# A change to a kernel

A Trainium2 kernel in Tile. Each change is traced through the code before it is run; then its result is given, and at the end why.

## The inputs

From the reference program:

~~~python
D_MODEL = 1024
BATCH = 1
SEQ = 512
DEPTH = 2
CHUNK = 64
QBLK = 128
POOL_WIDTH = D_MODEL
POOL_GROUPS = 4
POOL_GROUP = POOL_WIDTH // POOL_GROUPS
POOL_WINDOWS = (2, 4, 8, 16)
DIFF_QK_DIM = 128
DIFF_V_DIM = 2 * DIFF_QK_DIM
DIFF_HEADS = D_MODEL // DIFF_V_DIM
DIFF_QK_WIDTH = DIFF_HEADS * 2 * DIFF_QK_DIM
DIFF_V_WIDTH = DIFF_HEADS * DIFF_V_DIM
ROT_DIM = DIFF_QK_DIM // 4
ROPE_THETA = 500000.0
N_BRANCHES = 2
IN_WIDTH = POOL_WIDTH + 2 * DIFF_QK_WIDTH + DIFF_V_WIDTH + N_BRANCHES * D_MODEL
FFN_HIDDEN = -(-8 * D_MODEL // (3 * 256)) * 256
NORM_EPS = 1e-6
kernel_name = "hybrid_pool_diffattn_gated_block"
_drawn_inputs = setup_inputs
def setup_inputs(seed: int = 0) -> dict:
    key = jax.random.key(seed)
    ks = jax.random.split(key, 16)
    f32 = jnp.float32
    nrm = lambda k, shp, std: jax.random.normal(k, shp, f32) * std
    return {
        "x": jax.random.normal(ks[0], (BATCH, SEQ, D_MODEL), f32),
        "norm1_g": 1.0 + nrm(ks[1], (DEPTH, D_MODEL), 0.02),
        "w_in": nrm(ks[2], (DEPTH, D_MODEL, IN_WIDTH), D_MODEL ** -0.5),
        "q_norm_g": 1.0 + nrm(ks[3], (DEPTH, DIFF_QK_DIM), 0.02),
        "k_norm_g": 1.0 + nrm(ks[4], (DEPTH, DIFF_QK_DIM), 0.02),
        "lam_q1": nrm(ks[5], (DEPTH, DIFF_QK_DIM), 0.1),
        "lam_k1": nrm(ks[6], (DEPTH, DIFF_QK_DIM), 0.1),
        "lam_q2": nrm(ks[7], (DEPTH, DIFF_QK_DIM), 0.1),
        "lam_k2": nrm(ks[8], (DEPTH, DIFF_QK_DIM), 0.1),
        "subln_g": 1.0 + nrm(ks[9], (DEPTH, DIFF_V_DIM), 0.02),
        "pool_w": nrm(ks[10], (DEPTH, POOL_GROUPS, POOL_GROUP, POOL_GROUP), POOL_GROUP ** -0.5),
        "pool_scale": 1.0 + nrm(ks[11], (DEPTH, POOL_WIDTH), 0.02),
        "w_out": nrm(ks[12], (DEPTH, D_MODEL, D_MODEL), D_MODEL ** -0.5),
        "norm2_g": 1.0 + nrm(ks[13], (DEPTH, D_MODEL), 0.02),
        "w_ffn_in": nrm(ks[14], (DEPTH, D_MODEL, 2 * FFN_HIDDEN), D_MODEL ** -0.5),
        "w_ffn_out": nrm(ks[15], (DEPTH, FFN_HIDDEN, D_MODEL), FFN_HIDDEN ** -0.5),
    }
def setup_inputs(seed=0):
    import zlib
    import numpy as np
    out = dict(_drawn_inputs(seed))
    spreads = {}
    factors = {'q_norm_g': 6.743,
     'k_norm_g': 6.864,
     'lam_k2': 4.866,
     'subln_g': 5.255,
     'pool_scale': 4.975,
     'norm2_g': 3.154}
    for name, (base, spread) in spreads.items():
        noise = np.random.default_rng([zlib.crc32(name.encode()), seed]).standard_normal(out[name].shape)
        drawn = base * np.exp(spread * noise) if base else spread * noise
        out[name] = __import__('jax').numpy.asarray(drawn.astype(out[name].dtype))
    for name, factor in factors.items():
        out[name] = (out[name] * factor).astype(out[name].dtype)
    return out
~~~

## The kernel

This version passes the check below. Parts that the changes do not touch are left out, as marked.

~~~python
import heapq
import math
from contextlib import ExitStack
import concourse.bass as bass
import concourse.tile as tile
from concourse import mybir
from concourse.masks import make_identity
from concourse._compat import with_exitstack
F32 = mybir.dt.float32
F32R = mybir.dt.float32r
BF16 = mybir.dt.bfloat16
AF = mybir.ActivationFunctionType
ALU = mybir.AluOpType
AX = mybir.AxisListType
PSUM = bass.MemoryType.PSUM
P = 128
D = 1024
S = 512
L = 2
NT = S // P
KD = D // P
QK = 128
VD = 256
CHUNK = 64
ROT = 32
HALF = ROT // 2
THETA = 500000.0
FF = 2816
EPS = 1e-6
WINDOWS = (2, 4, 8, 16)
MASKED = -3.0e38
RAWS, SPLITS = 7, 6
WARM = 8
GROUPS = (0, 4, 8, 12, 16)
PRODUCTS = (1, 4, 5, 6, 2, 7, 3)
LOADS = {1: (0, 0), 4: (1, 4), 5: (1, 0), 2: (0, 4)}
UNITS = {(0, 2): [(-1, 0)], (0, 7): [(-1, 1)], (0, 3): [(-1, 2)], (1, 1): [(-1, 3)],
         (1, 7): [(0, 0)], (1, 3): [(0, 1)], (2, 1): [(0, 2)], (2, 4): [(0, 3)],
         (2, 7): [(1, 0)], (2, 3): [(1, 1)], (3, 1): [(1, 2)], (3, 4): [(1, 3)],
         (3, 7): [(2, 0)], (3, 3): [(2, 1)], (4, 1): [(2, 2)], (4, 7): [(2, 3)]}
ODD = 20
HIDDEN_AT = {ODD: ("m",), 0: ("mj", "u"), 4: ("pr", "m"), 8: ("mj", "u"), 12: ("pr", "m"), 16: ("mj", "u")}
R_QG, R_LAM = 0, 256
ORDER = (3, 2, 1, 0)
SCORE_WAIT, PROB_WAIT, AV_WAIT, NORM_WAIT, MERGE_WAIT = 33600, 25200, 11400, 15000, 15000
QK_AWAY, SCORE_AWAY, PROB_AWAY, AV_AWAY, MERGE_AWAY = 28000, 26000, 32000, 18000, 24000
NORMED, ROTATED, JOINED, GATED, SUMMED, GATE = 7200, 2400, 2400, 4800, 9600, 2400
HIDDEN_DELAYS = (26000, 28000), (8000, 14000)
def weight_plan():
    plan = []
    def block(name, layer, cols, k0=0, k1=KD):
        for k in range(k0, k1, 2):
            plan.append((name, layer, (k, k + 1), cols))
    def span(*parts):
        return [c for a, n in parts for c in range(a, a + n)]
    def qk(j):
        return span((1024 + 256 * j, 256), (2048 + 256 * j, 256))
    def vg(j):
        return span((3072 + 256 * j, 256), (5120 + 256 * j, 256))
    def ug(j):
        return span((256 * j, 256), (4096 + 256 * j, 256))
    def gate_up(f):
        return span((P * f, 256), (FF + P * f, 256))
    for layer in range(L):
        for i, j in enumerate(ORDER):
            block("w_in", layer, qk(j))
            if i >= 2:
                for cb in range(2):
                    k = 2 * ORDER[i - 2]
                    block("w_out", layer, span((512 * cb, 512)), k, k + 2)
            block("w_in", layer, vg(j))
            if i:
                block("w_in", layer, ug(ORDER[i - 1]))
        block("w_in", layer, ug(ORDER[3]))
        ks = [2 * j + a for j in ORDER[2:] for a in range(2)]
        for d in range(4):
            plan.append(("w_out", layer, ks, span((P * d, P), (P * (d + 4), P))))
        for k in range(4):
            plan.append(("w_ffn_in", layer, (k, k + 4), gate_up(ODD)))
        def out(f0, pairs):
            for i in pairs:
                plan.append(("w_ffn_out", layer, range(f0, f0 + 4), span((256 * i, 256))))
        def quarter(f0, side, k0, h):
            plan.append(("w_ffn_in", layer, (k0 + 2 * h, k0 + 2 * h + 1), gate_up(f0 + 2 * side)))
        for g, f0 in enumerate(GROUPS):
            for n in PRODUCTS:
                for h in range(2 if n in LOADS else 0):
                    quarter(f0, *LOADS[n], h)
                for source, i in UNITS.get((g, n), ()):
                    if source < 0:
                        if not i % 2:
                            block("w_ffn_out", layer, span((256 * i, 512)), ODD, ODD + 2)
                    else:
                        out(GROUPS[source], (i,))
        out(GROUPS[-2], range(4))
        out(GROUPS[-1], range(4))
    return plan
# ... lines 98 to 108 left out
):
    nc = tc.nc
    const = ctx.enter_context(tc.tile_pool(name="const", bufs=1))
    sb = ctx.enter_context(tc.tile_pool(name="sb", bufs=1))
    ps = ctx.enter_context(tc.tile_pool(name="ps", bufs=1, space=PSUM))
    hbm = ctx.enter_context(tc.tile_pool(name="hbm", bufs=1, space=bass.MemoryType.DRAM))
    def mm_ps():
        return ps.tile([P, 512], F32, name="mm", tag="mm", bufs=8)
    s_ps = tr_ps = mm_ps
    const.tile([P, 32], F32, name="pad")
    ident = const.tile([P, P], F32, name="ident")
    tab = const.tile([P, 2 * NT * ROT + 4 * 16], F32, name="tab")
    mhalf = const.tile([P, 4], F32, name="mhalf")
    scale = const.tile([P, 3 * L * KD + 4 * L], F32, name="scale")
    lam_tile = const.tile([P, 3 * L], F32, name="lam")
    neglam = [lam_tile[:, i:i + 1] for i in range(L)]
    l2s = [lam_tile[:, L + 2 * i:L + 2 * i + 2] for i in range(L)]
    cos_t = tab[:, :NT * ROT].rearrange("p (t r) -> p t r", t=NT)
    sin_t = tab[:, NT * ROT:2 * NT * ROT].rearrange("p (t r) -> p t r", t=NT)
    inv_t = tab[:, 2 * NT * ROT:].rearrange("p (j c) -> p j c", j=4)
    for tag, width, bufs in (("ss", 1, 4), ("r", 4, 4), ("ss4", 4, 4), ("st", 2, 4), ("mx", 2, 4), ("rc", 2, 4), ("sso", 1, 4),
                             ("head", 16, 2), ("stats", 24, 2)):
        sb.tile([P, width], F32, name=tag, tag=tag, bufs=bufs)
    sb.tile([P, 4, 4, ROT], F32, name="m12", tag="m12")
    halves = [sb.tile([P, 2, S], F32, name=f"res{i}", tag=f"res{i}") for i in range(KD // 2)]
    res = [halves[d // 2][:, d % 2, :] for d in range(KD)]
    lams = [sb.tile([P, 2, 2, QK], F32, name="lv", tag="up", bufs=2) for i in range(L)]
    sb.tile([P, 16 + S], F32, name="us", tag="us", bufs=2)
    def spread(row):
        return row.partition_broadcast(P)
    rotary, rms_rows = {}, {}
    def gain_column(layer, i):
        k = 3 * L * KD + 4 * layer + i
        return scale[:, k:k + 1]
    def head_gains(layer):
        g = sb.tile([P, 2, S], F32, name="hg", tag="hg")
        rms_rows[layer] = g[:, 1, :]
        cs, sn = rotary[layer] = [g[:, 0, i * VD:(i + 1) * VD].rearrange("p (a t r) -> p a t r", a=2, t=NT) for i in range(2)]
        row = sb.tile([P, 2, ROT], F32, name="gr", tag="m12")
        for a in range(2):
            nc.sync.dma_start(row[:, a, :], spread(rows[layer][R_QG + QK * a:R_QG + QK * a + ROT]))
        for a in range(2):
            def times(to, table, gains):
                nc.gpsimd.tensor_tensor(to, table, gains.unsqueeze(1).broadcast_to(list(table.shape)), op=ALU.mult)
# ... lines 153 to 158 left out
    def lambdas():
        for layer in range(L):
            lam_init = 0.8 - 0.6 * math.exp(-0.3 * layer)
            lv, nl = lams[layer], neglam[layer]
            lp = sb.tile([P, 2, QK], F32, name="lp", tag="qn", bufs=3)
            nc.vector.tensor_mul(lp, lv[:, :, 0, :], lv[:, :, 1, :])
            l2 = l2s[layer]
            nc.vector.tensor_reduce(l2, lp, axis=AX.X, op=ALU.add)
            nc.scalar.activation(l2, l2, AF.Exp)
            nc.vector.tensor_sub(nl, l2[:, 1:2], l2[:, 0:1])
            nc.vector.tensor_scalar_add(nl, nl, -lam_init)
    plan = weight_plan()
    at = [0]
    transfers = []
    def split(hi, lo, src):
        return nc.scalar.copy(hi, src), nc.vector.tensor_sub(lo, src, hi.bitcast(F32))
    def split_half(hi, lo, src):
        half = nc.scalar.activation(hi, src, AF.Copy, scale=0.5)
        return half, nc.vector.scalar_tensor_tensor(lo, src, 0.5, hi.bitcast(F32), op0=ALU.mult, op1=ALU.subtract)
    def loaded():
        i = at[0]
        at[0] += 1
        raw = sb.tile([P, 2, 512], F32, name="raw", tag="raw", bufs=RAWS)
        transfers.append(nc.sync.dma_start(raw.rearrange("p a b -> p (a b)"), wts[i]))
        return raw, i
    made = [None, None]
    def parts(raw, piece_no=None):
        hi = sb.tile([P, 2, 512], F32R, name="whi", tag="whi", bufs=SPLITS)
        lo = sb.tile([P, 2, 512], F32R, name="wlo", tag="wlo", bufs=SPLITS)
        if piece_no is None:
            made[:] = split(hi, lo, raw)
        else:
            nc.scalar.copy(hi, raw)
            made[0] = nc.scalar.activation(lo, raw, AF.Copy, scale=-1.0)
            nc.gpsimd.dma_start(lo.rearrange("p a b -> p (a b)"), wts[piece_no], accum_op=ALU.add)
        return hi, lo
    def rows_of(pair, n=2):
        hi, lo = (x.rearrange("p a b -> p (a b)").rearrange("p (k c) -> p k c", k=n) for x in pair)
        return [(hi[:, k, :], lo[:, k, :]) for k in range(n)]
    def piece(n=2, by_dma=False):
        raw, i = loaded()
        return rows_of(parts(raw, i if by_dma else None), n)
    def wblock(n):
        return [pair for _ in range(n // 2) for pair in piece()]
    clock = [0]
    waiting = []
    count = [0]
    running = [False]
    def later(delay, what):
        heapq.heappush(waiting, (clock[0] + delay, count[0], what))
        count[0] += 1
    def after(delay, what):
        if delay:
            later(delay, what)
        else:
            what()
    def run_due(done=None):
        if running[0]:
            return
        running[0] = True
        while waiting and (waiting[0][0] <= clock[0] if done is None else not done()):
            heapq.heappop(waiting)[2]()
        running[0] = False
        assert done is None or done()
    chain = [None]
    def chained():
        return tc.issue_after(chain[0].ins) if chain[0] is not None else ExitStack()
    def three(acc, a, b, start, stop):
        (ah, al), (bh, bl) = a, b
        check = dict(skip_group_check=True)
        nc.tensor.matmul(acc, lhsT=ah, rhs=bh, start=start, stop=False, **check)
        nc.tensor.matmul(acc, lhsT=ah, rhs=bl, start=False, stop=False, **check)
        last = nc.tensor.matmul(acc, lhsT=al, rhs=bh, start=False, stop=stop, **check)
        clock[0] += 3 * 512
        return last
    def in_turn(acc, pairs, start=True, stop=True):
        for i, (a, b) in enumerate(pairs):
            run_due()
            with chained() if not i else ExitStack():
                last = three(acc, a, b, start and not i, stop and i == len(pairs) - 1)
        chain[0] = last
    def product(acc, pairs):
        n = len(pairs)
        for i, ((ah, al), (bh, bl)) in enumerate(pairs):
            run_due()
            nc.tensor.matmul(acc, lhsT=ah, rhs=bh, start=i == 0, stop=False)
            nc.tensor.matmul(acc, lhsT=ah, rhs=bl, start=False, stop=False)
            last = nc.tensor.matmul(acc, lhsT=al, rhs=bh, start=False, stop=i == n - 1)
            clock[0] += 3 * acc.shape[-1]
        return last
    def transpose(dst, src):
        nc.tensor.transpose(dst, src, ident)
        clock[0] += 2 * P
    def turned(src, n, tag=None, bufs=1, near=None, wait=0):
        if near is None:
            near = sb.tile([P, n * P], F32, name="near", tag=tag, bufs=bufs)
        away = hbm.tile([P, n * P], F32, name="away", tag="away", bufs=8)
        nc.vector.transpose(near.rearrange("p (c k j) -> p k c j", c=4, k=n), src.rearrange("p (k c i) -> p k c i", k=n, c=4))
        nc.sync.dma_start(away, near)
        def back():
            for c in range(4):
                nc.sync.dma_start(
                    near[32 * c:32 * (c + 1), :].rearrange("i (q r) -> i q r", q=4),
                    away.rearrange("(q i) (c r) -> c i q r", q=4, c=4)[c])
        def back_behind():
            with tc.issue_after(transfers[-1].ins):
                back()
        if wait:
            later(wait, back_behind)
        else:
            back()
        return near.rearrange("p (q k j) -> p k q j", q=4, k=n)
    def squares_of(x):
        return x.rearrange("p k (q j) -> p k q j", q=4)
    def rsqrt_mean(ss, n, width, times=(1.0,), eps=None):
        r = sb.tile([P, width], F32, name="r", tag="r", bufs=4)
        part = width // len(times)
        for i, f in enumerate(times):
            cs = slice(i * part, (i + 1) * part)
            e = EPS / (f * f) if eps is None else eps[i]
            nc.vector.tensor_scalar(r[:, cs], ss[:, cs], 1.0 / (n * f * f), e, op0=ALU.mult, op1=ALU.add)
        nc.gpsimd.tensor_tensor(r, r, mhalf[:, :width], op=ALU.pow)
        return r
    def small(name, width=1):
        return sb.tile([P, width], F32, name=name, tag=name, bufs=4)
    ready = set()
    def need(*keys):
        run_due(lambda: all(k in ready for k in keys))
    def gain(i, k):
        return scale[:, L * KD + i * KD + k:L * KD + i * KD + k + 1]
    def new_xT():
        xh = sb.tile([P, KD, S], F32R, name="xh", tag="xh")
        xl = sb.tile([P, KD, S], F32R, name="xl", tag="xl")
        return xh, xl
    def pair(name, tag, n):
        return [sb.tile([P, n, S], F32R, name=name + part, tag=tag, bufs=2) for part in "hl"]
    def rotate(qn, t, layer):
        cs, sn = rotary[layer]
        both = sb.tile([P, 4, 4, ROT], F32, name="m12", tag="m12")
        def by(to, x, table):
            to, x = (v.rearrange("p (a h) r -> p a h r", a=2) for v in (to, x))
            nc.vector.tensor_mul(to, x, table.unsqueeze(2).broadcast_to(list(x.shape)))
        m1, m2 = both[:, 0], both[:, 1]
        by(m1, qn[:, :, :ROT], cs[:, :, t, :])
        for a in range(2):
            b = (1 - a) * HALF
            here = slice(a * HALF, (a + 1) * HALF)
            by(m2[:, :, here], qn[:, :, b:b + HALF], sn[:, :, t, here])
        nc.vector.tensor_add(qn[:, :, :ROT], m1, m2)
    def token(t):
        return slice(t * P, (t + 1) * P)
    nc.scalar.dma_start(scale, scales)
    cold = sb.tile([P, 512], BF16, name="cold", tag="mt", bufs=3)
    nc.vector.memset(cold, 0.0)
    loaded_table = sb.tile([P, 1], F32, name="table", tag="sso", bufs=4)
# ... lines 314 to 317 left out
    for _ in range(WARM):
        nc.tensor.matmul(warm, lhsT=cold[:, :P], rhs=cold, start=True, stop=True)
    xh, xl = new_xT()
    wraws = [sb.tile([P, 4, 512], F32, name="raw4", tag="qk", bufs=2) for _ in range(2)]
    first_acc = [tr_ps(), tr_ps(), s_ps(), s_ps()]
    squares = [None]
    ones = const.tile([P, 1], F32, name="ones")
    nc.vector.memset(ones, 1.0)
    stats = [None]
    folded = [None]
    def square_pair(src, n=2):
        sq = sb.tile([P, 2, S], F32, name="sq", tag="mj", bufs=2)
        if n == 1:
            nc.scalar.activation(sq, src[0], AF.Square)
        else:
            for a in range(2):
                nc.scalar.activation(sq[:, a, :], src[a], AF.Square)
        if squares[0] is None:
            squares[0] = sq
        else:
            nc.vector.tensor_add(squares[0], squares[0], sq)
    def token_stats(full, bank=mm_ps):
        st = sb.tile([P, 6, NT], F32, name="stats", tag="stats", bufs=2)
        stats[0] = st
        sq = sb.tile([P, S], F32, name="sq2", tag="ta", bufs=2)
        folded[0] = nc.vector.tensor_add(sq, squares[0][:, 0, :], squares[0][:, 1, :])
        squares[0] = None
        ss = bank()[:, :NT]
        for t in range(NT):
            nc.tensor.matmul(ss[:, t:t + 1], lhsT=sq[:, token(t)], rhs=ones, start=True, stop=True)
        nc.vector.tensor_scalar(st[:, 0, :], ss, 1.0 / D, EPS, op0=ALU.mult, op1=ALU.add)
        nc.gpsimd.tensor_tensor(st[:, 1, :], st[:, 0, :], mhalf, op=ALU.pow)
# ... lines 350 to 355 left out
    def first_step(i):
        xr = halves[i]
        wr = wraws[i // 2][:, i % 2 * 2:(i % 2 + 1) * 2, :]
        hi = sb.tile([P, 2, 512], F32R, name="whi", tag="whi", bufs=SPLITS)
        lo = sb.tile([P, 2, 512], F32R, name="wlo", tag="wlo", bufs=SPLITS)
        assert at[0] == i
        at[0] += 1
        for ks in (slice(0, 1), slice(1, 2)) if not i else (slice(0, 2),):
            for to, src in ((wr, wts), (xr, x_t)):
                nc.sync.dma_start(to[:, ks, :], src[i].rearrange("p (a s) -> p a s", a=2)[:, ks, :])
        for ks in ((slice(0, 1), slice(1, 2)) if not i else (slice(0, 2),)):
            with ExitStack() as behind:
                if ks.start:
                    behind.enter_context(tc.issue_after(made.ins))
                if i or ks.start:
                    split(hi[:, ks, :], lo[:, ks, :], wr[:, ks, :])
                else:
                    nc.scalar.copy(hi[:, 0, :], wr[:, 0, :])
# ... lines 374 to 386 left out
    def first_products(t, steps):
        for k, wh, wl in steps:
            ah, al = xh[:, k, token(t)], xl[:, k, token(t)]
            nc.tensor.matmul(first_acc[t], lhsT=ah, rhs=wh, start=not k, stop=False)
            nc.tensor.matmul(first_acc[t], lhsT=ah, rhs=wl, start=False, stop=False)
            nc.tensor.matmul(first_acc[t], lhsT=al, rhs=wh, start=False, stop=k == KD - 1)
            clock[0] += 3 * 512
    steps = [first_step(i) for i in range(KD // 2)]
    k, wh, wl = steps[0][0]
    for a, b in ((xh, wh), (xl, wh), (xh, wl)):
        for t in range(NT):
            nc.tensor.matmul(first_acc[t], lhsT=a[:, 0, token(t)], rhs=b, start=a is xh and b is wh, stop=False)
    clock[0] += 3 * NT * 512
    for step in steps[0][1:] + steps[1]:
        for t in range(NT):
            first_products(t, [step])
    nc.sync.dma_start(tab, tables)
    head_gains(0)
    def spread_rms(layer):
        row = tr_ps()
        for t in range(NT):
            transpose(row[:, token(t)], stats[0][:, 1, t:t + 1].broadcast_to([P, P]))
        nc.scalar.copy(rms_rows[layer], row)
    for layer in range(L):
        lam_init = 0.8 - 0.6 * math.exp(-0.3 * layer)
        if layer:
            head_gains(layer)
        later(81600, lambda layer=layer: spread_rms(layer))
        def x_tok(t):
            return [(xh[:, k, token(t)], xl[:, k, token(t)]) for k in range(KD)]
        def x_all(t0=0, t1=NT):
            return [(xh[:, k, t0 * P:t1 * P], xl[:, k, t0 * P:t1 * P]) for k in range(KD)]
        def cut(pairs, c0, c1):
            return [(h[:, c0:c1], l[:, c0:c1]) for h, l in pairs]
        def attention(j, before, then):
            if before is not None:
                need(*((layer, before, "s", t) for t in range(NT)))
            at_start = not layer and j == ORDER[0]
            roomy = layer and j == ORDER[0]
            norm_eps = {}
            qh, ql = pair("q", "qk", 4)
            mj = sb.tile([P, 2, S], F32, name="mj", tag="mj", bufs=2)
            def v_at(v, t):
                return v[:, t // 2, t % 2 * VD:(t % 2 + 1) * VD]
            def turn(t, qn):
                if at_start:
                    tp = tr_ps()
                    for h in range(4):
                        transpose(tp[:, h * P:(h + 1) * P], qn[:, h, :])
                    into, src = [x[:, :, token(t)] for x in (qh, ql)], tp.rearrange("p (h c) -> p h c", h=4)
                else:
                    into, src = [squares_of(x[:, :, token(t)]) for x in (qh, ql)], qn
                nc.scalar.activation(src[:, :2], src[:, :2], AF.Copy, scale=gain_column(layer, 0))
                split(*into, src)
                later(SCORE_WAIT if at_start else SCORE_AWAY, lambda: scores(t))
            def scores(t):
                width = (t + 1) * P
                pr = sb.tile([P, 2, S], F32, name="pr", tag="m" if at_start and t > 1 else "pr", bufs=2)
                prob = [pr[:, c, :width] for c in range(2)]
                st = small("st", 2)
                mx = small("mx", 2)
                for c in range(2):
                    sc = s_ps()
                    product(sc[:, :width], [(
                        (qh[:, c, token(t)], ql[:, c, token(t)]), (qh[:, 2 + c, :width], ql[:, 2 + c, :width]))])
                    nc.vector.memset(sc[:CHUNK, width - CHUNK:width], MASKED)
                    nc.vector.tensor_reduce(mx[:, c:c + 1], sc[:, :width], axis=AX.X, op=ALU.max, negate=True)
                    nc.scalar.activation(prob[c], sc[:, :width], AF.Exp, bias=mx[:, c:c + 1], accum_out=st[:, c:c + 1])
                norm_eps[j, t] = rc = small("rc", 2)
                def joined():
                    nc.vector.reciprocal(rc[:, 1:2], st[:, 1:2])
                    nc.vector.scalar_tensor_tensor(rc[:, 0:1], rc[:, 1:2], st[:, 0:1], neglam[layer], op0=ALU.mult, op1=ALU.mult)
                    nc.vector.scalar_tensor_tensor(prob[0], prob[1], rc[:, 0:1], prob[0], op0=ALU.mult, op1=ALU.add)
                    nc.scalar.activation(rc[:, 1:2], st[:, 0:1], AF.Square, scale=EPS ** 0.5 / (1.0 - lam_init))
                    if at_start:
                        later(PROB_WAIT + (4000 if t == NT - 1 else 0) - JOINED, lambda: turn_prob(t, prob[0]))
                    else:
                        near = turned(prob[0], t + 1, *(("ta", 2) if roomy else ()), near=None if roomy else prob[1])
                        later(PROB_AWAY - JOINED, lambda: turn_prob(t, near))
                    ready.add((layer, j, "s", t))
                after(JOINED, joined)
            def turn_prob(t, pr):
                if at_start:
                    tp = tr_ps()
                    for k in range(t + 1):
                        transpose(tp[:, token(k)], pr[:, token(k)])
                if at_start and t % 2:
                    ah, al = (sb.tile([P, S], F32R, name="a" + p, tag="u", bufs=2) for p in "hl")
                elif roomy and t % 2:
                    both = sb.tile([P, 2, S], F32R, name="a", tag="m", bufs=2)
                    ah, al = both[:, 0, :], both[:, 1, :]
                else:
                    ah, al = (sb.tile([P, S], F32R, name="a" + p, tag="a" + p) for p in "hl")
                width = (t + 1) * P
                if at_start:
                    split(ah[:, :width], al[:, :width], tp[:, :width])
                else:
                    split(*(squares_of(x[:, :width].rearrange("p (k c) -> p k c", c=P)) for x in (ah, al)), pr)
                later(AV_WAIT if at_start else AV_AWAY, lambda: weighted(t, ah, al))
            def weighted(t, ah, al):
                if (layer, j, "v", t) not in ready:
                    later(2400, lambda: weighted(t, ah, al))
                    return
                o = mm_ps()[:, :VD]
                product(o, [((ah[:, token(k)], al[:, token(k)]), (v_at(vh, k), v_at(vl, k))) for k in range(t + 1)])
                ss = small("sso")
                m = sb.tile([P, VD], F32, name="mt", tag="mt", bufs=3)
                nc.scalar.activation(m, o, AF.Square, accum_out=ss)
                r = rsqrt_mean(ss, VD, 1, (1.0 - lam_init,), [norm_eps[j, t][:, 1:2]])
                def gated():
                    nc.vector.scalar_tensor_tensor(m, o, r, tb[t // 2][:, t % 2, :], op0=ALU.mult, op1=ALU.mult)
                    ready.add((layer, j, "o", t))
                    if at_start:
                        later(MERGE_WAIT - GATED, lambda: turn_out(t, m))
                    else:
                        near = turned(m, 2, "mt", 3)
                        later(MERGE_AWAY - GATED, lambda: turn_out(t, near))
                after(GATED, gated)
            def turn_out(t, m):
                if at_start:
                    tp = tr_ps()
                    for a in range(2):
                        transpose(tp[:, a * P:(a + 1) * P], m[:, a * P:(a + 1) * P])
                    into, src = mj[:, :, token(t)], tp[:, :VD].rearrange("p (a c) -> p a c", a=2)
                else:
                    into, src = squares_of(mj[:, :, token(t)]), m
                for a in range(2):
                    nc.scalar.activation(into[:, a], src[:, a], AF.Copy, scale=gain_column(layer, 2 + a))
                ready.add((layer, j, "mj", t))
            if not at_start:
                w = wblock(KD)
            held = []
            def evicted(t, acc):
                qn = sb.tile([P, 4, QK], F32, name="qn", tag="qn", bufs=3)
                ss = small("ss4", 4)
                for h in range(4):
                    nc.scalar.activation(qn[:, h, :], acc[:, h * QK:(h + 1) * QK], AF.Square, accum_out=ss[:, h:h + 1])
                r = rsqrt_mean(ss, QK, 4, (QK ** -0.5, 1.0), [stats[0][:, i, t:t + 1] for i in (3, 4)])
                def normed():
                    for h in range(4):
                        nc.scalar.activation(qn[:, h, :], acc[:, h * QK:(h + 1) * QK], AF.Copy, scale=r[:, h:h + 1])
                    after(ROTATED, rotated)
                def rotated():
                    rotate(qn, t, layer)
                    tag = ("us", 2) if roomy and t % 2 else ("qn", 3)
                    near = qn if at_start else turned(qn.rearrange("p h c -> p (h c)"), 4, *tag)
                    later((17400 + 5700 * t if at_start else QK_AWAY) - NORMED - ROTATED, lambda: turn(t, near))
                after(NORMED, normed)
            for t in range(NT):
                if at_start:
                    acc = first_acc[t]
                    first_products(t, steps[2])
                    if t == 1:
                        token_stats(True)
                        evicted(*held.pop())
                    first_products(t, steps[3])
                    if not t:
                        held.append((t, acc))
                        continue
                else:
                    acc = mm_ps()
                    product(acc, list(zip(x_tok(t), w)))
                    if layer and j == ORDER[0] and t < 2:
                        held.append((t, acc))
                        if not t:
                            continue
                        token_stats(True, s_ps)
                        evicted(*held.pop(0))
                evicted(t, acc)
                if t == 1 and then is not None:
                    then()
            if before is not None:
                need(*((layer, before, "o", t) for t in range(NT)))
            vh, vl = pair("v", "v", 2)
            tb = [sb.tile([P, 2, VD], F32, name="tb", tag="tb", bufs=2) for _ in range(2)]
            with tc.issue_after(folded[0].ins) if at_start else ExitStack():
                w = wblock(KD)
            if at_start:
                with tc.issue_after(transfers[-1].ins):
                    for i in range(L):
                        nc.sync.dma_start(lams[i].rearrange("p a b c -> p (a b c)"), spread(rows[i][R_LAM:R_LAM + 4 * QK]))
            for t in range(NT):
                acc = mm_ps()
                product(acc, list(zip(x_tok(t), w)))
# ... lines 571 to 576 left out
                ready.add((layer, j, "v", t))
                if at_start and t == 1:
                    lambdas()
            return mj
        def pool_weights(j):
            raw = sb.tile([P, 2, VD], F32, name="pwr", tag="raw", bufs=RAWS)
            nc.scalar.dma_start(raw.rearrange("p a b -> p (a b)"), pool_w[layer, j])
            both = sb.tile([P, 2, 2, VD], F32R, name="pw", tag="pw")
            hi, lo = both[:, 0], both[:, 1]
            split(hi, lo, raw)
            return [(hi[:, a, :], lo[:, a, :]) for a in range(2)]
        def windowed(j, c, acc, uh, ul):
            window = WINDOWS[j]
            up = sb.tile([P, 16 + S], F32, name="up", tag="up", bufs=2)
# ... lines 591 to 593 left out
            while step < window:
                cur = sb.tile([P, 16 + S], F32, name="us", tag="us", bufs=2)
# ... lines 596 to 598 left out
            head = sb.tile([P, 16], F32, name="head", tag="head", bufs=2)
# ... lines 600 to 603 left out
            def rounded():
                split(uh[:, c, :], ul[:, c, :], prev[:, 16:])
                ready.add((layer, j, "u", c))
            after(SUMMED, rounded)
        def merged(j, mj, mh, ml):
# ... lines 609 to 616 left out
            for c in range(2):
                acc = mm_ps()
                product(acc, list(zip(cut(w, VD + c * P, VD + (c + 1) * P), x_all())))
                ta = sb.tile([P, S], F32, name="ta", tag="ta", bufs=2)
                nc.vector.tensor_mul(ta, acc, rms_rows[layer])
                gates.append(ta)
                def bent(c=c, ta=ta):
                    nc.scalar.activation(ta, ta, AF.Tanh, scale=0.5)
                    ready.add((layer, j, "g", c))
                after(GATE, bent)
            need(*((layer, j, "mj", t) for t in range(NT)), *((layer, j, x, c) for x in "ug" for c in range(2)))
            for c in range(2):
                y = mm_ps()
                product(y, list(zip(cut(pw, c * P, (c + 1) * P), [(uh[:, a, :], ul[:, a, :]) for a in range(2)])))
                ta = gates[c]
                k = KD * layer + 2 * j + c
                nc.vector.scalar_tensor_tensor(ta, ta, 1.0, y, op0=ALU.add, op1=ALU.mult)
                nc.vector.scalar_tensor_tensor(ta, ta, scale[:, k:k + 1], mj[:, c, :], op0=ALU.mult, op1=ALU.add)
                split_half(mh[:, c, :], ml[:, c, :], ta)
        def add_out(d, acc, cs=slice(0, S)):
            return nc.vector.tensor_add(res[d][:, cs], acc, res[d][:, cs])
        def cols(pairs, i):
            return cut(pairs, i * P, (i + 1) * P)
        class Sets:
            def __init__(self):
                self.xh, self.xl = new_xT()
                self.raw = []
                self.made = {}
            def put(self, i):
                g = [gain(2 * layer + 1, d) for d in (i, i + 4)]
                raw = sb.tile([P, 2, S], F32, name="xg", tag=("u", "pr")[i // 2], bufs=2)
                self.raw.append(raw)
                for a in range(2):
                    nc.scalar.activation(raw[:, a, :], res[i + 4 * a], AF.Copy, scale=g[a])
                hi, lo = ([x[:, i, :], x[:, i + 4, :]] for x in (self.xh, self.xl))
                for a in range(2):
                    split(hi[a], lo[a], raw[:, a, :])
                square_pair([res[i], res[i + 4]])
            def sums(self):
                t1 = [sb.tile([P, 4, VD], F32R, name="xt" + p, tag="v", bufs=2) for p in "hl"]
                two = [sb.tile([P, 2, 4, VD], F32R, name="xr" + p, tag="qk", bufs=2) for p in "hl"]
                left, right = slice(0, VD), slice(VD, S)
                for i, raw in enumerate(self.raw):
                    a, b = raw[:, 0, :], raw[:, 1, :]
                    nc.vector.tensor_sub(a[:, left], a[:, right], a[:, left])
                    split(t1[0][:, i, :], t1[1][:, i, :], a[:, left])
                for i, raw in enumerate(self.raw):
                    a, b = raw[:, 0, :], raw[:, 1, :]
                    nc.vector.tensor_sub(a[:, right], b[:, right], a[:, right])
                    nc.vector.tensor_sub(b[:, right], b[:, right], a[:, left])
                    split(two[0][:, 0, i, :], two[1][:, 0, i, :], b[:, right])
                    nc.vector.tensor_sub(b[:, left], b[:, left], b[:, right])
                self.made = {5: t1, 6: [x[:, 0] for x in two], 7: [x[:, 1] for x in two]}
            def third(self):
                for i, raw in enumerate(self.raw):
                    split(*(x[:, i, :] for x in self.made[7]), raw[:, 0, VD:])
            def fourth(self):
                for i, raw in enumerate(self.raw):
                    split(self.xh[:, i, VD:], self.xl[:, i, VD:], raw[:, 1, :VD])
            def of(self, n):
                if n in self.made:
                    return self.made[n]
                ks, cs = {1: (0, 0), 2: (4, 0), 3: (4, VD), 4: (0, VD)}[n]
                return [x[:, ks:ks + 4, cs:cs + VD] for x in (self.xh, self.xl)]
        def project_out(j):
            w = []
            for d in range(KD):
                if not d % 4:
                    w = piece()
                acc = mm_ps()
                product(acc, [(cols(w, d % 4)[a], (ms[j][0][:, a, :], ms[j][1][:, a, :])) for a in range(2)])
                add_out(d, acc)
        def last_out(x):
            for i in range(4):
# ... lines 691 to 694 left out
                if not i:
                    for a in range(2):
                        in_turn(accs[a], pairs[a][:2], stop=False)
                for a in range(2):
                    in_turn(accs[a], pairs[a][0 if i else 2:], i > 0)
# ... lines 700 to 702 left out
        class Hidden:
            def __init__(self, f0, tag):
                self.f0 = f0
                self.parts = [sb.tile([P, 2, 2, VD], F32R, name="f" + p, tag=tag, bufs=2) for p in "hl"]
                self.h = {}
                for i in range(2):
                    hidden[f0 + i] = [x[:, :, i, :] for x in self.parts]
            def put(self, half, t, gate, up):
                if half not in self.h:
                    self.h[half] = sb.tile([P, 2, 2, P], F32, name="h", tag="tb", bufs=2)
                h = self.h[half]
                n = 2 * half + t
                th = sb.tile([P, VD], F32, name="th", tag="mt", bufs=3)
# ... lines 716 to 719 left out
                if t:
                    back, done = HIDDEN_DELAYS[self.f0 >= GROUPS[-1] and self.f0 < ODD]
                    near = turned(h.rearrange("p i t c -> p (i t c)"), 4, ("up", "us")[half], 2, wait=back)
                    later(back + done, lambda: self.back(half, near))
            def back(self, half, near):
                with tc.issue_after(made[0].ins), tc.issue_after(made[1].ins):
                    split(*(squares_of(x[:, half].rearrange("p i c -> p (i c)").rearrange("p (k c) -> p k c", c=P))
                            for x in self.parts), near)
                ready.add((layer, self.f0, half))
        def odd_group(x):
            to = Hidden(ODD, *HIDDEN_AT[ODD])
            w = [piece(2, k % 2 > 0) for k in range(4)]
            accs = [mm_ps(), mm_ps(), tr_ps(), tr_ps()]
            for k in range(4):
                for t in range(NT):
                    in_turn(accs[t], [((x.xh[:, k + 4 * a, token(t)], x.xl[:, k + 4 * a, token(t)]), w[k][a])
                                      for a in range(2)], not k)
                if not k:
                    x.sums()
            x.fourth()
            token_stats(False)
            for t in range(NT):
                to.put(t // 2, t % 2, accs[t][:, :VD], accs[t][:, VD:])
        def out_unit(d, w, f0, n, end=False):
            need(*((layer, f, half) for f in range(f0, f0 + n, 2) for half in range(2)))
            spans = [slice(0, S)] if not end or d < KD - 1 else [slice(0, VD), slice(VD, S)]
            for cs in spans:
                acc = mm_ps()
                if len(spans) == 1:
                    into = acc.rearrange("p (a b) -> p a b", a=2)
                    moving = [hidden[f] for f in range(f0, f0 + n)]
                else:
                    acc = acc[:, :VD]
                    into = acc
                    moving = [[x[:, cs.start // VD, :] for x in hidden[f]] for f in range(f0, f0 + n)]
                in_turn(into, list(zip(w, moving)))
                add_out(d, acc, cs)
                if end:
                    nc.sync.dma_start(out[d][:, cs], res[d][:, cs])
        odd_piece = [None]
        def odd_units(i):
            if not i % 2:
                odd_piece[0] = piece()
            for a in range(2):
                out_unit(2 * i + a, cols(odd_piece[0], 2 * (i % 2) + a), ODD, 2)
        def pair_units(f0, i, end=False):
            w = piece(4)
            for a in range(2):
                out_unit(2 * i + a, cols(w, a), f0, 4, end)
        def group(g, x):
            f0 = GROUPS[g]
            to = [Hidden(f0 + 2 * i, HIDDEN_AT[f0][i]) for i in range(2)]
            sets, raws = {}, {}
            a, b, c = [s_ps() for _ in range(2)], None, [tr_ps() for _ in range(2)]
            def temp(tag, bufs=1):
                return sb.tile([P, 512], F32, name="c" + tag, tag=tag, bufs=bufs)
            def prepare(n):
# ... lines 777 to 783 left out
                for h in range(2):
# ... lines 785 to 788 left out
                    elif n == 6:
                        made_of = sb.tile([P, 2, 512], F32, name="s2", tag=("pw", "hg")[h])
# ... lines 791 to 798 left out
                    sets[n].append(parts(made_of))
            def multiply(n, to, start=True):
                xs = x.of(n)
                for h in range(2):
                    w = rows_of(sets[n][h])
                    for t in range(2):
                        in_turn(to[t], [(tuple(p[:, 2 * h + k, token(t)] for p in xs), w[k]) for k in range(2)],
                                start and not h)
            x1, x2, x4 = [None] * 2, [None] * 2, [None] * 2
            for n in PRODUCTS:
                prepare(n)
# ... lines 810 to 813 left out
                for t in range(2):
                    if n == 1:
                        x1[t] = temp("ta", 2)
                        nc.scalar.copy(x1[t], a[t])
                    elif n == 4:
                        x4[t] = temp(*(("qn", 3), ("m12",))[t])
                        nc.scalar.copy(x4[t], b[t])
                    elif n == 6:
                        x2[t] = temp("qn", 3)
                        nc.vector.tensor_add(x2[t], b[t], x1[t])
                    elif n == 2:
                        to[0].put(0, t, a[t][:, :VD], a[t][:, VD:])
                    elif n == 7:
                        nc.vector.tensor_add(x1[t], b[t], x1[t])
                        c22 = temp(("ah", "al")[t])
                        nc.vector.tensor_add(c22, c[t], x1[t])
                        to[1].put(1, t, c22[:, :VD], c22[:, VD:])
# ... lines 831 to 833 left out
                if n == 7:
                    for t in range(2):
                        nc.vector.tensor_add(x4[t], x4[t], x1[t])
                        to[1].put(0, t, x4[t][:, :VD], x4[t][:, VD:])
                if n == 5 and not g:
                    x.third()
                for source, i in UNITS.get((g, n), ()):
# ... lines 841 to 844 left out
        def next_x(i):
            nonlocal xh, xl
            if not i:
                xh, xl = new_xT()
            for d in (2 * i, 2 * i + 1):
                g = gain(2 * layer + 2, d)
                nc.scalar.activation(xh[:, d, :], res[d], AF.Copy, scale=g)
                nc.vector.scalar_tensor_tensor(xl[:, d, :], res[d], g, xh[:, d, :].bitcast(F32), op0=ALU.mult, op1=ALU.subtract)
            square_pair([res[2 * i], res[2 * i + 1]])
        ms, mjs = {}, {}
        def mix(i):
            j = ORDER[i]
            if i == 2:
                need(*((layer, ORDER[3], "s", t) for t in range(NT)))
                ms[j] = pair("m", "qk", 4)
            else:
                ms[j] = pair("m", "m", 2)
            merged(j, mjs[j], *ms[j])
# ... lines 863 to 876 left out
        for i in range(4):
            pair_units(GROUPS[-1], i, layer == L - 1)
            if layer < L - 1:
                next_x(i)
    assert at[0] == len(plan) and not waiting
def constants():
    import numpy as np
# ... lines 884 to 888 left out
    def by_token(a):
        return a.reshape(NT, P, ROT).transpose(1, 0, 2).reshape(P, NT * ROT)
# ... lines 891 to 895 left out
def kernel(**inputs):
# ... lines 897 to 920 left out
    args = [nc.dram_tensor(k, v.shape, mybir.dt.from_np(v.dtype), kind="ExternalInput").ap() for k, v in arrays.items()]
    args.append(nc.dram_tensor("out_0", (KD, P, S), F32, kind="ExternalOutput").ap())
# ... lines 923 to 927 left out
~~~

## The check

Each version is built for the chip and then run in the instruction-level simulator with its race detector on. The run must end, and the outputs must be finite and agree with the reference within bounds. A version can fail by a data race, a semaphore race, a deadlock, NaN or inf, wrong values, a read of memory that it has not written, or a refusal by the build. The simulator fills memory that was never written with NaN and refuses most reads of bytes that still belong to an earlier tile. Tile gives a tile its slot at its first write; tiles of one tag take their slots in the order in which the code first writes them, while other ready work may be reordered; a deadlock over slots is found when the kernel is built.

## Change 1, to the kernel above

~~~diff
--- before.py
+++ after.py
@@ -42,9 +42,10 @@
 HIDDEN_AT = {ODD: ("m",), 0: ("mj", "u"), 4: ("pr", "m"), 8: ("mj", "u"), 12: ("pr", "m"), 16: ("mj", "u")}
 R_QG, R_LAM = 0, 256
 ORDER = (3, 2, 1, 0)
-SCORE_WAIT, PROB_WAIT, AV_WAIT, NORM_WAIT, MERGE_WAIT = 33600, 25200, 11400, 15000, 15000
+SCORE_WAIT, PROB_WAIT, AV_WAIT = 33600, 25200, 11400
 QK_AWAY, SCORE_AWAY, PROB_AWAY, AV_AWAY, MERGE_AWAY = 28000, 26000, 32000, 18000, 24000
 NORMED, ROTATED, JOINED, GATED, SUMMED, GATE = 7200, 2400, 2400, 4800, 9600, 2400
+EARLY_BACK = 9600
 HIDDEN_DELAYS = (26000, 28000), (8000, 14000)
 def weight_plan():
     plan = []
@@ -249,7 +250,7 @@
     def transpose(dst, src):
         nc.tensor.transpose(dst, src, ident)
         clock[0] += 2 * P
-    def turned(src, n, tag=None, bufs=1, near=None, wait=0):
+    def turned(src, n, tag=None, bufs=1, near=None, wait=0, behind=True):
         if near is None:
             near = sb.tile([P, n * P], F32, name="near", tag=tag, bufs=bufs)
         away = hbm.tile([P, n * P], F32, name="away", tag="away", bufs=8)
@@ -264,7 +265,7 @@
             with tc.issue_after(transfers[-1].ins):
                 back()
         if wait:
-            later(wait, back_behind)
+            later(wait, back_behind if behind else back)
         else:
             back()
         return near.rearrange("p (q k j) -> p k q j", q=4, k=n)
@@ -429,7 +430,7 @@
             def v_at(v, t):
                 return v[:, t // 2, t % 2 * VD:(t % 2 + 1) * VD]
             def turn(t, qn):
-                if at_start:
+                if at_start and t < 2:
                     tp = tr_ps()
                     for h in range(4):
                         transpose(tp[:, h * P:(h + 1) * P], qn[:, h, :])
@@ -458,18 +459,13 @@
                     nc.vector.scalar_tensor_tensor(rc[:, 0:1], rc[:, 1:2], st[:, 0:1], neglam[layer], op0=ALU.mult, op1=ALU.mult)
                     nc.vector.scalar_tensor_tensor(prob[0], prob[1], rc[:, 0:1], prob[0], op0=ALU.mult, op1=ALU.add)
                     nc.scalar.activation(rc[:, 1:2], st[:, 0:1], AF.Square, scale=EPS ** 0.5 / (1.0 - lam_init))
-                    if at_start:
-                        later(PROB_WAIT + (4000 if t == NT - 1 else 0) - JOINED, lambda: turn_prob(t, prob[0]))
-                    else:
-                        near = turned(prob[0], t + 1, *(("ta", 2) if roomy else ()), near=None if roomy else prob[1])
-                        later(PROB_AWAY - JOINED, lambda: turn_prob(t, near))
+                    near = turned(prob[0], t + 1, *(("ta", 2) if roomy else ()), near=None if roomy else prob[1],
+                                  wait=EARLY_BACK * at_start, behind=False)
+                    wait = PROB_WAIT + (4000 if t == NT - 1 else 0) if at_start else PROB_AWAY
+                    later(wait - JOINED, lambda: turn_prob(t, near))
                     ready.add((layer, j, "s", t))
                 after(JOINED, joined)
             def turn_prob(t, pr):
-                if at_start:
-                    tp = tr_ps()
-                    for k in range(t + 1):
-                        transpose(tp[:, token(k)], pr[:, token(k)])
                 if at_start and t % 2:
                     ah, al = (sb.tile([P, S], F32R, name="a" + p, tag="u", bufs=2) for p in "hl")
                 elif roomy and t % 2:
@@ -478,10 +474,7 @@
                 else:
                     ah, al = (sb.tile([P, S], F32R, name="a" + p, tag="a" + p) for p in "hl")
                 width = (t + 1) * P
-                if at_start:
-                    split(ah[:, :width], al[:, :width], tp[:, :width])
-                else:
-                    split(*(squares_of(x[:, :width].rearrange("p (k c) -> p k c", c=P)) for x in (ah, al)), pr)
+                split(*(squares_of(x[:, :width].rearrange("p (k c) -> p k c", c=P)) for x in (ah, al)), pr)
                 later(AV_WAIT if at_start else AV_AWAY, lambda: weighted(t, ah, al))
             def weighted(t, ah, al):
                 if (layer, j, "v", t) not in ready:
@@ -496,20 +489,11 @@
                 def gated():
                     nc.vector.scalar_tensor_tensor(m, o, r, tb[t // 2][:, t % 2, :], op0=ALU.mult, op1=ALU.mult)
                     ready.add((layer, j, "o", t))
-                    if at_start:
-                        later(MERGE_WAIT - GATED, lambda: turn_out(t, m))
-                    else:
-                        near = turned(m, 2, "mt", 3)
-                        later(MERGE_AWAY - GATED, lambda: turn_out(t, near))
+                    near = turned(m, 2, "mt", 3, wait=EARLY_BACK * at_start, behind=False)
+                    later(MERGE_AWAY - GATED, lambda: turn_out(t, near))
                 after(GATED, gated)
             def turn_out(t, m):
-                if at_start:
-                    tp = tr_ps()
-                    for a in range(2):
-                        transpose(tp[:, a * P:(a + 1) * P], m[:, a * P:(a + 1) * P])
-                    into, src = mj[:, :, token(t)], tp[:, :VD].rearrange("p (a c) -> p a c", a=2)
-                else:
-                    into, src = squares_of(mj[:, :, token(t)]), m
+                into, src = squares_of(mj[:, :, token(t)]), m
                 for a in range(2):
                     nc.scalar.activation(into[:, a], src[:, a], AF.Copy, scale=gain_column(layer, 2 + a))
                 ready.add((layer, j, "mj", t))
@@ -528,8 +512,9 @@
                     after(ROTATED, rotated)
                 def rotated():
                     rotate(qn, t, layer)
-                    tag = ("us", 2) if roomy and t % 2 else ("qn", 3)
-                    near = qn if at_start else turned(qn.rearrange("p h c -> p (h c)"), 4, *tag)
+                    tag = ("us", 2) if at_start or roomy and t % 2 else ("qn", 3)
+                    plain = at_start and t < 2
+                    near = qn if plain else turned(qn.rearrange("p h c -> p (h c)"), 4, *tag, wait=EARLY_BACK * at_start, behind=False)
                     later((17400 + 5700 * t if at_start else QK_AWAY) - NORMED - ROTATED, lambda: turn(t, near))
                 after(NORMED, normed)
             for t in range(NT):
~~~

### Trace

1. Hunks in order.
   - Constants: `NORM_WAIT` and `MERGE_WAIT` go; `EARLY_BACK = 9600` is new.
   - `turned`: new flag `behind`; a waited return uses `back_behind` or plain `back`. Touches `near`, the DRAM tag `away` and the sync queue.
   - `turn`: with `at_start`, PE transposes remain only for t < 2; t = 2, 3 read a DMA-turned `near`.
   - `joined` / `turn_prob`: with `at_start`, probabilities now go through `turned` into `prob[1]`; the PE transposes and one `mm` bank go.
   - `gated` / `turn_out`: with `at_start`, `m` is turned into a second tile of tag `mt` (3 slots), return after 9600, `turn_out` after 19200.
   - `rotated`: with `at_start`, t = 2, 3 use a `near` of tag `us` (2 slots).

2. Removed names. Are `NORM_WAIT` or `MERGE_WAIT` still read? The printed use of `MERGE_WAIT` was in `gated` and is removed. `NORM_WAIT` has no printed use. Nothing printed fails here.

3. Is `near` read before it is returned? For q: the return falls due at +9600 and `turn` at 17400+5700t-9600, which is 19200 (t=2) and 24900 (t=3). For probabilities: 9600 against 22800, or 26800 for t=3. For outputs: 9600 against 19200. The heap pops by due time, even in a forced `need`, so each `back` is written before its reader. Tile then orders the data dependencies. Closed.

4. Shapes. Probabilities have width (t+1)·128, `n = t + 1`, and `near=prob[1]` has the same width. Before the transpose overwrites `prob[1]`, the `scalar_tensor_tensor` has read it. `m` is [128, 256] with n = 2. q is 512 wide, in a `us` slot of 528 floats. The split in `turn_prob` goes through `squares_of` on F32R destinations with an F32 source of equal block counts. VectorE and ScalarE touch only SBUF here, and the Trainium skill's VectorE page gives its transpose as 32×32 blocks, which the block return through DRAM completes. Closed.

5. Tag `us`, at start. Two tiles, q2 and q3; the next attention begins with `need(... "s", t)`, so their readers are traced before later users. Two slots suffice. Tag `away`: at the start each tile's `back` carries no `issue_after` edge. Closed.

6. Tag `mt`, 3 slots. Each token needs `m` (first written by `nc.scalar.activation(m, o, AF.Square, ...)`) and then `near` (first written by the transpose that reads `m`). Slot of `m_t` is freed only after `near_t` is written. If m0, m1 and m2 are all first written before near0, can near0 ever get a slot? The order must be computed from the clock.

7. Clock up to the end of v.
   - At loop entry: 6144 + 3·4·1536 = 24576, taking two k per step. `spread_rms` falls due at 106176.
   - First q products: evictions at 33792, 36864, 43008, 49152. v products begin at 49152 in steps of 1536.
   - `normed` 0 and 1 run at 49152, `rotated` 0 and 1 at 52224, `rotated` 2 at 53760, `rotated` 3 at 59904.
   - `turn` falls due at 60024, 65724, 72960, 84804. It runs at 61440 (+1024 for transposes), 67072 (+1024), 74240, 84992.
   - `scores` fall due at 96064, 101696, 107840, 118592. `scores(0)` runs at 97280 and adds 768. v ends at 101120.

8. The second attention forces the scores with `need`, while the clock moves only by products.
   - `joined(0)` at 101120: `turn_prob(0)` due 123920.
   - `scores(1)` adds 1536, `joined(1)` at 102656: due 125456.
   - `spread_rms` adds 1024; `scores(2)` adds 2304; `joined(2)` at 105984: due 128784.
   - `scores(3)` adds 3072; `joined(3)` at 109056: due 135856.
   The due times of tokens 0 and 2 are now 4864 apart.

9. q products of the second attention run from 109056 in steps of 1536. `turn_prob` no longer adds clock.
   - `turn_prob(0)` at 124416: `weighted(0)` due 135816.
   - `turn_prob(1)` at 125952: `weighted(1)` due 137352.
   - `turn_prob(2)` at 129024: `weighted(2)` due 140424.
   - At 136704 `weighted(0)` pops. v is ready. Its product adds 768, clock 137472; `gated(0)` due 142272. `turn_prob(3)` pops too. `weighted(1)`, due 137352, pops in the same `run_due` and adds 1536, clock 139008; `gated(1)` due 143808.
   - Next pair: 140544. `weighted(2)`, due 140424, pops ahead of `gated(0)`, adds 2304, clock 142848. Only then does `gated(0)` pop and write near0.

10. First-write order in `mt` is therefore m0, m1, m2, near0. After the third, all three slots are held. near0 waits for a slot; m0 waits for near0's transpose and m1, m2 wait for near1, near2, which come later in tag order. `cold`, the earlier `mt` tile, is used only by warm-up and frees its slot, which does not help: there are three in all. Reordering other ready work cannot release anything, because each holder's last reader is itself a write of a waiting tile.

11. Would the old code meet it? It turned `m` on PE into PSUM, so `m` needed no second `mt` tile: m3 merely waited for `turn_out(0)`. In the other attentions `weighted` follows q evictions some 12288 apart, far above GATED = 4800, so each near follows its m. The pile-up is specific to the start.

12. Does a left-out line alter this? A `then` callback in the second attention could advance the clock; `weight_plan` puts no extra weights inside i = 1 between q and v, so none is indicated. `gated(0)` falls due 1848 after `weighted(2)`, so a modest clock shift keeps the order. `token_stats` and `first_step` have unseen lines; a common offset moves all dues except that of `spread_rms`.

13. Weighing. The moved reads, shapes, `us` and `away` close. The `mt` cycle follows from the trace order and does not depend on run-time timing, so it should be met first, when the slots are assigned. The forecast is a slot deadlock; the uncertainty is in the left-out lines that could shift the clock.

Verdict before the run: it deadlocks (chance of passing: 12 in 100).

### Result

The version deadlocked.

~~~text
DeadlockException: Deadlock detected!
Tile up_2328 (needed by I-2329, InstMemset from kernel.py::576) is waiting for a slot of tag 'up' (without tag= or offset=, a tile's tag is its name) of pool 'sb' (bufs=2); all of that tag's slots are held by up_1393, up_1465.
Tile us_1402 (needed by I-1403, InstMemset from kernel.py::581) is waiting for a slot of tag 'us' (without tag= or offset=, a tile's tag is its name) of pool 'sb' (bufs=2); all of that tag's slots are held by us_1396, us_1399.
Tile near_876 (needed by I-878, InstStreamTranspose from kernel.py::257) is waiting for a slot of tag 'mt' of pool 'sb' (bufs=3); all of that tag's slots are held by mt_830, mt_847, mt_866.
Tile whi_1308 (needed by I-1310, InstTensorCopy from kernel.py::175) is waiting for a slot of tag 'whi' (without tag= or offset=, a tile's tag is its name) of pool 'sb' (bufs=6); all of that tag's slots are held by whi_1032, whi_1038, whi_1044, whi_1050, whi_1296, whi_1302.
Tile raw_1807 (needed by I-1808, InstDMACopy from kernel.py::183) is waiting for a slot of tag 'raw' (without tag= or offset=, a tile's tag is its name) of pool 'sb' (bufs=7); all of that tag's slots are held by raw_1306, raw_1312, raw_1628, raw_1634, raw_1640, raw_1646, raw_1752.
If the tiles on a line above must be live at the same time, raise bufs= for their tag or give some of them another tag.
  line 908, in kernel: with tile.TileContext(nc) as tc:
~~~

## Trying a fix

Step 10 found this cycle: `mt_830`, `mt_847`, `mt_866` are m0, m1, m2, and `near_876`, written by the transpose at line 257, is near0. The start's turned outputs need storage outside `mt`; each token's already-read `tb` slice has exactly 256 floats and costs no space.

~~~diff
--- before.py
+++ after.py
@@ -490,5 +490,6 @@
                     nc.vector.scalar_tensor_tensor(m, o, r, tb[t // 2][:, t % 2, :], op0=ALU.mult, op1=ALU.mult)
                     ready.add((layer, j, "o", t))
-                    near = turned(m, 2, "mt", 3, wait=EARLY_BACK * at_start, behind=False)
+                    near = turned(m, 2, "mt", 3, near=tb[t // 2][:, t % 2, :] if at_start else None,
+                                  wait=EARLY_BACK * at_start, behind=False)
                     later(MERGE_AWAY - GATED, lambda: turn_out(t, near))
                 after(GATED, gated)
~~~

At the start `m` frees its `mt` slot once transposed into `tb`, so m3 waits for no later `mt` tile. `tb` now lives until `turn_out`, whose DMAs and copies need nothing from the next attention's `tb`, so no new cycle appears. No space is added and the clock is unchanged. Risk remains in left-out evictions and in faults that this deadlock hid, perhaps behind the `up`, `us` or `whi` lines. Chance of passing: 80 in 100.

The patched version passed the check.

The run confirms that no slot cycle remains and that the check finds no other fault; the patched version was not run on a chip. The patch cures the fault and keeps the turned outputs of the change. It gives up early release of `tb`: the next attention's tiles wait for `turn_out` to read the copies. The calls outside the start still take two `mt` tiles per token; there only the spacing of the tokens keeps three `m` tiles from coming before a copy.

## Why change 1 failed

Tiles of one tag are first written in code order, by the check's text, so a copy traced after as many `m` tiles as there are slots cannot get the slot that it alone would free. Before the change the start turned `m` on PE into PSUM, and the last reader of `m` needed no `mt` slot.

On a chip. The build stops while the instructions are being ordered, so no program exists and nothing reaches a chip.

The trace in hindsight. The forecast was right, by the real cause. Steps 7 to 10 decided it. A recount of their clock confirms 101120 at the end of v, 109056 after the forced scores, and 142848 when `gated(0)` pops.

Three statements are false. Step 8 says that "the clock moves only by products", but the 1024 that it counts for `spread_rms` comes from transposes; its sums include it. Step 11 puts the q evictions of the other attentions "some 12288 apart". In layer 1's first attention token 0 is held until token 1's product is done, and `evicted` then runs for both at the same clock. Two `m` tiles may thus come before the first copy there, which three slots still allow. Step 12: "a common offset moves all dues except that of `spread_rms`". `later(81600, ...)` adds `clock[0]` at the layer's start, after `first_step`, so an offset from `first_step` moves that due time too; only one from `token_stats` inside the attention leaves it alone.

Step 12 rested on left-out lines: `then`, `token_stats` and `first_step`. Step 11's spacing for the remaining tokens was estimated, not run by hand. The patched version leaves the delays as they are and moves only the start's copies out of `mt`; its pass bears out the cycle of step 10.

To carry over. When a change gives each token a second tile of a tag that its first tile still holds, list the tag's first writes in order, and run the scheduling clock where delays set that order. If at any point every slot is held by a first tile whose copy is still to be written, the next copy cannot get a slot.
